# A change to a kernel

A Trainium2 kernel in raw Bass. Each change is traced through the code before it is run; then its result is given, and at the end why.

## The inputs

From the reference program:

~~~python
D_MODEL = 1024
BATCH = 1
SEQ = 512
DEPTH = 2
DEC_BATCH = 8
DEC_SEQ = 8
PAST_LEN = 4096
PAGE_SIZE = 128
N_MIXERS = 2
N_MLSTM = (DEPTH + 1) // 2
N_S5 = DEPTH // 2
M_HEADS = 8
QK_DIM = D_MODEL // 2
V_DIM = D_MODEL
DK = QK_DIM // M_HEADS
DV = V_DIM // M_HEADS
MLSTM_CHUNK = 64
IN_COLS = 2 * QK_DIM + 2 * V_DIM + 2 * M_HEADS
S5_GROUP = 16
S5_GROUPS = D_MODEL // S5_GROUP
S5_STATE = 64
DT_MIN = 0.001
DT_MAX = 0.1
D_FF = 4 * D_MODEL
EPS = 1e-6
kernel_name = "mlstm_s5_hybrid_decode_step"
~~~

The reference program's inputs, by name, type and shape:

~~~text
x_prompt: float32 [1, 512, 1024]
x_sample: float32 [8, 8, 1024]
state_mlstm_C: float32 [1, 8, 8, 64, 128]
state_mlstm_n: float32 [1, 8, 8, 64]
state_mlstm_m: float32 [1, 8, 8]
state_s5_re: float32 [1, 8, 64, 64]
state_s5_im: float32 [1, 8, 64, 64]
norm_mix_g: float32 [2, 1024]
norm_ffn_g: float32 [2, 1024]
norm_final_g: float32 [1024]
mlstm_w_in: float32 [1, 1024, 3088]
mlstm_b_i: float32 [1, 8]
mlstm_b_f: float32 [1, 8]
mlstm_head_norm_g: float32 [1, 1024]
mlstm_w_out: float32 [1, 1024, 1024]
s5_lambda_re: float32 [1, 64, 64]
s5_lambda_im: float32 [1, 64, 64]
s5_log_dt: float32 [1, 64]
s5_b_re: float32 [1, 64, 64, 16]
s5_b_im: float32 [1, 64, 64, 16]
s5_c_re: float32 [1, 64, 16, 64]
s5_c_im: float32 [1, 64, 16, 64]
s5_d: float32 [1, 1024]
s5_w_glu: float32 [1, 1024, 2048]
ffn_w_up: float32 [2, 1024, 4096]
ffn_w_down: float32 [2, 4096, 1024]
~~~

## The kernel

This version passes the check below. Parts that the changes do not touch are left out, as marked.

~~~python
from contextlib import ExitStack
import numpy as np
import concourse.bass as bass
from concourse import mybir
ALU = mybir.AluOpType
ACT = mybir.ActivationFunctionType
F32 = mybir.dt.float32
F32R = mybir.dt.float32r
P = 128
D = 1024
KT = D // P
B = 8
T = 8
TS = B * T
L = 512
N = TS + L
HN = N // 2
COLS = N // T
# ... lines 19 to 27 left out
SP = 64
GP = G // 2
# ... lines 30 to 73 left out
def build(nc, x_prompt, x_sample, st_C, st_n, st_m, st_re, st_im, g_mix, g_ffn, g_fin, w_in, b_i, b_f,
# ... lines 75 to 78 left out
    d_u = nc.dram_tensor("d_u", (T, GC, G, COLS), F32, kind="Internal").ap()
    d_y = nc.dram_tensor("d_y", (D, T, COLS), F32, kind="Internal").ap()
# ... lines 81 to 86 left out
    with ctx:
# ... lines 88 to 125 left out
        with ExitStack() as mixer:
# ... lines 127 to 137 left out
            Kblk = sb("Kblk", [TS, 2, B, DK], stack=mixer)
# ... lines 139 to 143 left out
            MB = sb("MB", [TS, B], stack=mixer)
# ... lines 145 to 152 left out
        with ExitStack() as s5_mem:
            EC = sb("EC", [P, GP, SP], stack=s5_mem)
            ES = sb("ES", [P, GP, SP], stack=s5_mem)
# ... lines 156 to 161 left out
            h0 = sb("h0", [P, 2, B, GP], stack=s5_mem)
# ... lines 163 to 171 left out
            with ExitStack() as buf_mem:
                buf_mem.enter_context(nc.sbuf_tensor("rbuf_tbuf", [P, 2, N], F32))
                hB = sb("hB", [P, 8, HN], stack=buf_mem)
            rowsel = ptmp[:, 0, 0:11 * GC]
            with ExitStack() as s5_run:
# ... lines 177 to 180 left out
                Hst = sb("Hst", [P, 2, 2, 4, COLS + 1], stack=s5_run)
                hP = sb("hP", [P, 2, GP], stack=s5_run)
                R2 = sb("R2", [P, COLS], stack=s5_run)
# ... lines 184 to 195 left out
        with ExitStack() as s5_a:
            U2 = sb("U2", [P, G, COLS], stack=s5_a)
# ... lines 198 to 201 left out
        hN = unat[:, 4, 0:2 * B * GP].rearrange("p (r b g) -> p r b g", r=2, b=B)
# ... lines 203 to 214 left out
        ps = ctx.enter_context(nc.psum_tensor("ps", [P, 8, 512], F32))
        def halves(ap):
            return ap.rearrange("p (n c) -> p n c", n=2)
        def steps(ap):
            return ap.rearrange("p (t b) -> p b t", t=T)
        def blocks(ap):
            return ap.rearrange("p (b t) -> p b t", t=T)
        pair_raw = (raw1[:], raw[:].rearrange("p s k c -> p (s k c)").rearrange("p (k c) -> p k c", c=2 * P))
        raw1_slabs = raw1[:].rearrange("p k c -> p (k c)").rearrange("p (s k c) -> p s k c", s=2, k=KT)
        def up_raw(slab):
            return raw1_slabs[:, behind(slab)] if behind(slab) in (0, 1) else raw[:, slab % 2]
        def quads(p):
            r = pair_raw[p % 2]
            return [r[:, 4 * k:4 * k + 4, m * P:(m + 1) * P] for m in range(2) for k in range(2)]
        def raw1_loads(p, extra=0):
            f, j = divmod(p, PAIRS_F)
            return 16 * (4 * f + j // 2 + 1 + extra)
        def pair_loads(p):
            return 16 * (p // 2 + 1) if p % 2 else raw1_loads(p)
        def two(w):
            return w.rearrange("p (h k) c -> p h k c", h=2)
        def slab_ps(s):
            return ps[:, 2 * s:2 * s + 2, 0:HN]
        def sems(names):
            return [ctx.enter_context(nc.semaphore(n)) for n in names.split()]
        (x_in, vec_in, lam_in, craw_in, nrow_in, gate_in, b_in, st5_in) = sems(
            "x_in vec_in lam_in craw_in nrow_in gate_in b_in st5_in")
        (dve_step, act_step, pool_step) = sems(
            "dve_step act_step pool_step")
        (const_done, xt_done, x_ready, vec_pe, vec_ready, lam_pe, lam_act, lam_dve, craw_pe, craw_ready) = sems(
            "const_done xt_done x_ready vec_pe vec_ready lam_pe lam_act lam_dve craw_pe craw_ready")
        (whi_done, w_ready, slab_done) = sems(
            "whi_done w_ready slab_done")
        (sq_done, sq0_done, sq7_done, acc_done, xhi_done, xg_ready, stat_done, rms_done, R_ready) = sems(
            "sq_done sq0_done sq7_done acc_done xhi_done xg_ready stat_done rms_done R_ready")
        (scaled, squared, hhi_done, hid_ready) = sems(
            "scaled squared hhi_done hid_ready")
        (gate_pe, gate_act, am_ready, q4_clear, q4_ready, m_ready, dec_rhs, tk_pe, ex_ready) = sems(
            "gate_pe gate_act am_ready q4_clear q4_ready m_ready dec_rhs tk_pe ex_ready")
        (att_const, kv_done, kv_act, kv_dve, osig_act, osig_ready, us_done, us_arg, us_exp, es_ready) = sems(
            "att_const kv_done kv_act kv_dve osig_act osig_ready us_done us_arg us_exp es_ready")
        (ub_out, s_done, exp_done, p1_done, p_done, p_masked) = sems(
            "ub_out s_done exp_done p1_done p_done p_masked")
        (qblk_ready, ncol_ready, pv3_done, pv_done, ot3_act, ot_act, ot_ready, ssq_done, ms_ready, rstd_ready, htok_ready,
         ht_done, hf_ready) = sems(
            "qblk_ready ncol_ready pv3_done pv_done ot3_act ot_act ot_ready ssq_done ms_ready rstd_ready htok_ready ht_done "
            "hf_ready")
        (kws_ready, upa_done, upb_done, cb_done, c_new, n_pe, n_rows) = sems(
            "kws_ready upa_done upb_done cb_done c_new n_pe n_rows")
        (bb_done, pool_pre, taps_done, kt_act, taps_set, taps_out, h0_act) = sems(
# ... lines 265 to 272 stand in the diff
            "fin_pe fin_act fin_ready xf_ready yt_done y_act y_dve y_out out_done")
        (pair_sums, hid_sums, x_added) = sems(
            "pair_sums hid_sums x_added")
        blk_in, ub_in, raw_in, ps_free, c_in, c_out, y2_out = (
            [ctx.enter_context(nc.semaphore(f"{n}{s}")) for s in range(2)]
            for n in ("blk_in", "ub_in", "raw_in", "ps_free", "c_in", "c_out", "y2_out"))
        u2_in = [ctx.enter_context(nc.semaphore(f"u2_in{j}")) for j in range(4)]
        mt_in = [ctx.enter_context(nc.semaphore(f"mt_in{j}")) for j in range(4)]
        u_out = yn_in = [ctx.enter_context(nc.semaphore(f"u_out_yn_in{k}")) for k in range(KT)]
        class Steps:
            def __init__(self, eng, own):
                self.eng, self.own, self.n = eng, own, 0
            def link(self, ins):
                self.n += 1
                ins.then_inc(self.own, 1)
                self.eng.wait_ge(self.own, self.n)
        def load_slab(sp, base, j, src):
            s = base % 2
            if base >= 2:
                sp.wait_ge(w_ready, split_no(base) - 2 + 2 * j)
            sp.dma_start(raw[:, s], src).then_inc(raw_in[s], 16)
        def split_hi(act, base, j):
            s = base % 2
            if base >= 2:
                act.wait_ge(slab_done, product_no(base) - 2 + 2 * j)
            act.wait_ge(raw_in[s], 16 * raw_no(base) + 16 * j)
            nc.scalar.activation(whi[:, s], raw[:, s], ACT.Copy).then_inc(whi_done, 1)
        def split_lo(dve, base, j):
            s = base % 2
            dve.wait_ge(whi_done, split_no(base) + 2 * j)
            nc.vector.tensor_tensor(wlo[:, s], raw[:, s], whi[:, s].bitcast(F32),
                                    ALU.subtract).then_inc(w_ready, 1)
        def product(pe, base, j, rhs, ready=None, ks=range(KT)):
            s = base % 2
            hi, lo = rhs
            if 0 in ks:
                pe.wait_ge(w_ready, split_no(base) + 2 * j)
                if base >= 2:
                    pe.wait_ge(ps_free[s], base // 2 + j)
            for k in ks:
                if ready:
                    pe.wait_ge(ready[0], ready[1] + k + 1)
                for n, (w, a) in enumerate(((whi, hi), (whi, lo), (wlo, hi))):
                    for c in range(2):
                        last = nc.tensor.matmul(ps[:, 2 * s + c, 0:HN], w[:, s, k, :],
                                                a[:, k, c * HN:(c + 1) * HN],
                                                start=(k == 0 and n == 0), stop=(k == KT - 1 and n == 2))
            if KT - 1 in ks:
                last.then_inc(slab_done, 1)
# ... lines 322 to 374 left out
        A2 = ps[:, 0].rearrange("p (r q c) -> p r q c", r=2, q=4)
        R2P = ps[:, 1, 0:COLS]
# ... lines 377 to 383 left out
        def _(sp):
# ... lines 385 to 393 left out
            with nc.allow_non_contiguous_dma(reason="80 numbers"):
                sp.dma_start(gs[:, M0:M0 + B], st_m[0].rearrange("b h -> h b")).then_inc(gate_in, 16)
# ... lines 396 to 434 left out
            with nc.allow_non_contiguous_dma(reason="72 numbers"):
                sp.dma_start(s_m[0].rearrange("b h -> h b"), gs[:, MPT:MPT + B]).then_inc(out_done, 16)
                sp.dma_start(p_m[0].rearrange("b h -> h b"), gs[:, MPT + B:MPT + B + 1]).then_inc(out_done, 16)
# ... lines 438 to 522 left out
            def load_u(j):
                for k in (2 * j, 2 * j + 1):
                    sp.wait_ge(u_out[k], 16 * T)
                g = slice(16 * j, 16 * j + 16)
                sp.dma_start(U2[:, g, :], d_u.rearrange("i c g b -> (i c) g b")[:, g]).then_inc(u2_in[j], 16)
            def store_u(k):
                sp.wait_ge(u_ready, k + 1)
                for i in range(T):
                    t = T - 1 - i
                    sp.dma_start(d_u[i, :, 8 * k:8 * k + 8].rearrange("c g b -> g c b"),
                                 unat[:, k % 6, t * COLS:(t + 1) * COLS]).then_inc(u_out[k], 16)
# ... lines 534 to 558 left out
            def store_y(n, steps):
                first, last = Y_GROUPS[n][0], Y_GROUPS[n][-1]
                sp.wait_ge(yev_ready, last + 1)
# ... lines 562 to 609 left out
        def _(pool):
# ... lines 611 to 630 left out
            own.link(nc.gpsimd.affine_select(out=MB[:], in_=MB[:], compare_op=ALU.is_ge, fill=0.0, base=0,
                                             pattern=[[-T, B]], channel_multiplier=1))
            own.link(nc.gpsimd.affine_select(out=MB[:], in_=MB[:], compare_op=ALU.is_ge, fill=0.0, base=T - 1,
                                             pattern=[[T, B]], channel_multiplier=-1))
            own.link(nc.gpsimd.tensor_copy(Msk[:].rearrange("s (b t) -> s b t", b=B),
                                           MB[:].unsqueeze(2).to_broadcast([TS, B, T])))
# ... lines 637 to 654 left out
            def keys(h):
# ... lines 656 to 663 left out
                nc.gpsimd.tensor_tensor(Kblk[:, s], Kws[0:TS, s, 0, :].unsqueeze(1).to_broadcast([TS, B, DK]),
                                        MB[:].unsqueeze(2).to_broadcast([TS, B, DK]), ALU.mult).then_inc(kws_ready, 1)
# ... lines 666 to 737 left out
                g = slice(4 * k, 4 * k + 4)
                c = [cT[:, ri, g, :].unsqueeze(2).to_broadcast([P, 4, T + 1, GC]) for ri in range(2)]
                a = [PW[:, v, :, g].rearrange("p j g -> p g j").unsqueeze(3).to_broadcast([P, 4, T + 1, GC]) for v in range(3)]
                tmp = [ptmp[:, i].rearrange("p (g j c) -> p g j c", g=4, c=GC) for i in range(2)]
                t = nc.gpsimd.tensor_tensor
                t(tmp[0], c[0], a[0], ALU.mult)
                own.link(t(tmp[1], c[1], a[1], ALU.mult))
                own.link(t(CA[:, 0, g], tmp[0], tmp[1], ALU.subtract))
                t(tmp[0], c[0], a[2], ALU.mult)
                own.link(t(tmp[1], c[1], a[0], ALU.mult))
                own.link(t(CA[:, 1, g], tmp[0], tmp[1], ALU.subtract))
            def gains(k, tmp=gtmp[:]):
                g = slice(4 * k, 4 * k + 4)
                v = [bb[:, ri, g, :].unsqueeze(2).to_broadcast([P, 4, T, GC]) for ri in range(2)]
                a = [PW[:, ri, 0:T, g].rearrange("p j g -> p g j").unsqueeze(3).to_broadcast([P, 4, T, GC]) for ri in range(2)]
                gs = gains_by[k % 2]
                re, im, tmp = (t.rearrange("p g (j c) -> p g j c", c=GC) for t in (gs[:, 0], gs[:, 1], tmp))
                t = nc.gpsimd.tensor_tensor
                if k:
                    pool.wait_ge(gs_ready, k)
                if k >= 2:
                    pool.wait_ge(gt_done, k - 1)
                t(re, v[0], a[0], ALU.mult)
                own.link(t(tmp, v[1], a[1], ALU.mult))
                own.link(t(re, re, tmp, ALU.subtract))
                t(im, v[0], a[1], ALU.mult)
                own.link(t(tmp, v[1], a[0], ALU.mult))
                t(im, im, tmp, ALU.add).then_inc(gs_ready, 1)
            gains(0, braw_row.rearrange("p (q c) -> p q c", q=4))
            pool.wait_ge(slab_done, product_no(PLAIN[1] + 7))
            own.link(nc.gpsimd.memset(bblk[:], 0.0))
            own.link(nc.gpsimd.memset(ktap[:, :, 0:PAD], 0.0))
            for g2 in range(2):
                hf = slice(g2 * SP, (g2 + 1) * SP)
                last = nc.gpsimd.tensor_copy(bblk[hf, :, :, g2, :], bb[hf])
            last.then_inc(bb_done, 1)
            pool.wait_ge(bb_done, 1)
            pool.wait_ge(hid_ready, HID0[1] - KT)
            gains(1)
            gains(2)
            pool.wait_ge(kt_act, 2)
            own_tap = ktap[:, :, PAD:PAD + GC]
            nc.gpsimd.tensor_tensor(own_tap, own_tap, dterm, ALU.add).then_inc(taps_set, 1)
            own.link(nc.gpsimd.memset(rowsel, 0.0))
            nc.gpsimd.memset(rowsel[:, 7 * GC:8 * GC], 1.0).then_inc(row_sel, 1)
            square_sums(pool, 2)
            pool.wait_ge(r2_pe, 1)
            own.link(nc.gpsimd.memset(Hst[:, :, :, :, B:B + 1], 0.0))
            nc.gpsimd.memset(rho[:, :, :, 0:1], 0.0).then_inc(s5_set, 1)
# ... lines 787 to 792 stand in the diff
            tmp = [GS[:, i // 2, 2 * (i % 2):2 * (i % 2) + 2, :].rearrange("p a b -> p (a b)").rearrange("p (b g) -> p b g", b=B)
                   for i in range(4)]
            cmul(tmp[2], tmp[3], a8, (h0[:, 0], h0[:, 1]), tmp)
            for ri in range(2):
                last = nc.gpsimd.tensor_tensor(hN[:, ri], hN[:, ri], tmp[2 + ri], ALU.add)
                if not ri:
                    own.link(last)
            last.then_inc(pool_pre, 1)
            pool.wait_ge(pool_pre, 1)
            square_sums(pool, 3)
            squares = hB[:].rearrange("p (s h) c -> p s (h c)", h=2)
            pool.wait_ge(sq0_done, KT + 2)
            nc.gpsimd.tensor_tensor(acc[:], squares[:, 0], squares[:, 1], ALU.add).then_inc(acc_done, 1)
            for k in range(2, 6):
                pool.wait_ge(sq0_done, KT + 1 + k)
                pool.wait_ge(acc_done, ACC0[4] + k - 1)
                nc.gpsimd.tensor_tensor(acc[:], acc[:], squares[:, k % 4], ALU.add).then_inc(acc_done, 1)
        @block.scalar
        def _(act):
            own = Steps(act, act_step)
            act.dma_start(lg[:, 0, :], lam_re[0].rearrange("(a b) p -> a (b p)", b=2)).then_inc(lam_in, 16)
            act.dma_start(lg[:, 1, :], lam_im[0].rearrange("(a b) p -> a (b p)", b=2)).then_inc(lam_in, 16)
            act.dma_start(dt2[:, 0, :], log_dt[0].rearrange("(a b) -> a b", b=2)).then_inc(lam_in, 16)
            for v, a in ((V_MIX0, g_mix), (V_FFN0, g_ffn), (V_HEAD, g_head), (V_SKIP, s5_d)):
                n = a.shape[0] * KT
                act.dma_start(vrow[v * KT:v * KT + n, :], a.rearrange("v (k p) -> (v k) p", p=P)).then_inc(vec_in, 16)
            act.dma_start(vrow[V_FIN * KT:(V_FIN + 1) * KT, :], g_fin.rearrange("(k p) -> k p", p=P)).then_inc(vec_in, 16)
            act.wait_ge(lam_in, 48)
            nc.scalar.activation(dt2[:, 1, :], dt2[:, 0, :], ACT.Exp).then_inc(lam_act, 1)
            act.wait_ge(lam_dve, 1)
            nc.scalar.activation(lg[:, 4, :], lg[:, 2, :], ACT.Exp)
            nc.scalar.activation(lg[:, 16, :], lg[:, 2, :], ACT.Exp, scale=float(T)).then_inc(lam_act, 1)
            act.wait_ge(lam_dve, 2)
            nc.scalar.activation(lg[:, 10:12, :], lg[:, 7:9, :], ACT.Sin).then_inc(lam_act, 1)
            split_hi(act, 0, 0)
            act.wait_ge(vec_ready, 1)
            for k in range(KT):
                prep_hi(act, k, 0, 0, 0, V_MIX0)
                nc.scalar.activation(sq0[k], x[:, k], ACT.Square).then_inc(sq0_done, 1)
                if k == 3:
                    split_hi(act, 1, 0)
            rms(act, 0)
            split_hi(act, 2, 0)
            split_hi(act, 3, 0)
            split_hi(act, 4, 0)
            act.wait_ge(gate_pe, 1)
            gz = halves(gw[:, GT1, :])
            act.wait_ge(gate_in, 48)
            own.link(nc.scalar.activation(gz, ps[0:8, 6:8, 0:HN], ACT.Abs, bias=gs[:, BF:BF + 1]))
# ... lines 842 to 846 left out
            nc.scalar.activation(gs[:, DEC:DEC + B], gs[:, DEC:DEC + B], ACT.Exp).then_inc(gate_act, 1)
# ... lines 848 to 854 left out
            nc.scalar.activation(TK[0:TS, 0, :], ps[0:TS, 4, 0:P], ACT.Copy)
            own.link(nc.scalar.activation(TK[:, 1:5, :], ps[:, 5, :].rearrange("p (i c) -> p i c", i=NB), ACT.Copy))
            nc.scalar.activation(EX[:], TK[:, :, 32:P], ACT.Exp).then_inc(ex_ready, 1)
            own.link(nc.scalar.activation(dcy[0:DK], ps[0:DK, 6, 0:64].rearrange("p (h b c) -> p h b c", h=H, c=2)[:, :, :, 0], ACT.Copy))
            nc.scalar.activation(dcy[DK:P], ps[DK:P, 6, 0:64].rearrange("p (h b c) -> p h b c", h=H, c=2)[:, :, :, 1],
                                 ACT.Copy).then_inc(ex_ready, 1)
# ... lines 861 to 868 left out
            for i in range(0, 12, 2):
                act.wait_ge(kv_done, i + 1)
                r = 2 * (i % 4)
                if i < 4:
                    nc.scalar.activation(Ktok[:, 1:5, i, :], ps[:, r, :].rearrange("p (i c) -> p i c", i=NB), ACT.Copy)
                    nc.scalar.activation(Ktok[0:TS, 0, i, :], ps[0:TS, r + 1, 0:P], ACT.Copy).then_inc(kv_act, 1)
                else:
                    nc.scalar.activation(Vtok[:, 1:5, i - 4, 0:DV], ps[:, r, :].rearrange("p (i c) -> p i c", i=NB), ACT.Copy)
                    nc.scalar.activation(Vtok[0:TS, 0, i - 4, 0:DV], ps[0:TS, r + 1, 0:P], ACT.Copy).then_inc(kv_act, 1)
# ... lines 878 to 886 left out
            def head_hi(h):
                act.wait_ge(hf_ready, h + 1)
                nc.scalar.activation(hid_hi[:, h], qkvo[:, 16 + h], ACT.Copy).then_inc(hhi_done, 1)
# ... lines 890 to 894 left out
            for h in range(H + 1):
# ... lines 896 to 904 left out
                if h < H:
# ... lines 906 to 908 left out
                    nc.scalar.activation(OT[:, 1:4, :], ps[:, 4, 0:3 * E1].rearrange("p (i c) -> p i c", i=3),
                                         ACT.Copy).then_inc(ot3_act, 1)
                    act.wait_ge(pv_done, h + 1)
                    nc.scalar.activation(OT[:, 4, :], ps[:, 5, 0:E1], ACT.Copy)
                    nc.scalar.activation(Is[:], ps[0:TS, 5, 2 * E1:3 * E1], ACT.Copy, scale=EX[0:TS, 0, 64 + h:65 + h]).then_inc(ot_act, 1)
# ... lines 914 to 916 left out
            nc.scalar.activation(TK[0:32, 0, :], ps[0:32, 6, 256:384], ACT.Copy)
            nc.scalar.activation(TK[0:H, 1, 0:DK], ps[0:H, 7, 0:DK], ACT.Copy).then_inc(n_rows, 1)
# ... lines 919 to 930 left out
            def gains_out(k):
                s = k % 2
                act.wait_ge(gt_done, k + 1)
                if k >= 2:
                    act.wait_ge(v_done, k - 1)
                elif k == 1:
                    for t in (2, 3):
                        act.wait_ge(u_out[t], 16 * T)
                nc.scalar.activation(GT[s].rearrange("p (r q) c -> p r (q c)", r=2), ps[:, GB[k]:GB[k] + 2, :],
                                     ACT.Copy).then_inc(gt_ready, 1)
            def plain_act():
                for f in (2, 3):
                    up, down = PLAIN[f - 2], PLAIN[f - 2] + 8
                    with act.Fori(0, 4) as j:
                        for q in range(2):
                            up_act(up + q, j, 8 * f + q + 2 * j)
                            nc.scalar.activation(tile(hid_hi, q + 2 * j), qbuf[:], ACT.Copy).then_inc(hhi_done, 1)
# ... lines 948 to 956 left out
                nc.scalar.activation(h0[:].rearrange("p r b g -> p (r b g)"), ps[:, 4, :], ACT.Copy).then_inc(h0_act, 1)
                for r in range(2):
                    nc.scalar.activation(ktap[:, 4 * r:4 * r + 4, PAD:TAPS], ps[:, 6 + r, :].rearrange("p (k c) -> p k c", k=4),
                                         ACT.Copy).then_inc(kt_act, 1)
# ... lines 961 to 964 left out
            def up_hi(slab):
# ... lines 966 to 972 left out
                nc.scalar.activation(whi[:, slab % 2], up_raw(slab), ACT.Copy).then_inc(whi_done, 1)
            def a11_hi(p):
# ... lines 975 to 977 left out
                nc.scalar.activation(wx_hi[:, 0], quads(p)[0], ACT.Copy).then_inc(whi_done, 1)
            def s12_hi(p):
# ... lines 980 to 982 left out
                nc.scalar.activation(two(whi[:, 1]), wsum[:, 0:2], ACT.Copy).then_inc(whi_done, 1)
            def s34_hi(p):
# ... lines 985 to 987 left out
                nc.scalar.activation(wx_hi[:, 1:3], wsum[:, 2:4], ACT.Copy).then_inc(whi_done, 1)
            def a2_hi(p):
                b, j = divmod(p, PAIRS_F)
                act.wait_ge(slab_done, pair_product(p - 1, 7) if j else product_no(UP[b] + 7))
                nc.scalar.activation(two(whi[:, 0]), pair_raw[p % 2][:, 4:8].rearrange("p k (m c) -> p m k c", m=2),
                                     ACT.Copy).then_inc(whi_done, 1)
# ... lines 994 to 1001 left out
            def block_act(b):
                l, f = layer(b)
                for e in range(8):
# ... lines 1005 to 1018 left out
                    if e % 2 == 0:
                        if f or kk:
                            act.wait_ge(hid_ready, hid_count(b, kk - 1, 3))
                        nc.scalar.activation(hB[:, 0:2].rearrange("p n c -> p (n c)"), tbuf[:], ACT.Square).then_inc(squared, 1)
                        act.wait_ge(squared, tile_count(b, e))
                        nc.scalar.activation(hB_hi[:, kk, 0], hB[:, 1], ACT.Copy)
                        act.wait_ge(hid_sums, 8 * b + 2 * kk + 1)
                        nc.scalar.activation(hB_hi[:, kk, 3], hB[:, 4], ACT.Copy).then_inc(hhi_done, 1)
                    else:
                        nc.scalar.activation(hB[:, 2:4].rearrange("p n c -> p (n c)"), tbuf[:], ACT.Square).then_inc(squared, 1)
                        act.wait_ge(squared, tile_count(b, e))
                        nc.scalar.activation(hB_hi[:, kk, 1:3], hB[:, 2:4], ACT.Copy).then_inc(hhi_done, 1)
                        act.wait_ge(hid_sums, 8 * b + 2 * kk + 2)
                        nc.scalar.activation(hB_hi[:, kk, 4:7], hB[:, 5:8], ACT.Copy).then_inc(hhi_done, 1)
                    if e == 6:
                        s34_hi(4 * b)
                for j in range(3):
                    p = 4 * b + j + 1
                    a11_hi(p)
                    s12_hi(p)
                    s34_hi(p)
                    a2_hi(p)
                    if b == 5:
                        for k in (2 * j, 2 * j + 1):
                            final_tile(k)
                if b < 5:
                    up_hi(UP[b] + 8)
                    up_hi(UP[b] + 9)
            act.wait_ge(out_done, 16 * 11)
            for s in range(2):
                act.wait_ge(c_out[s], 16 * 3 * 4)
            for b in range(2):
                block_act(b)
            plain_act()
            def y_hi(k):
                act.wait_ge(yn_in[k], 16 * T + 16)
                nc.scalar.activation(blocks(hid_hi[:, k]), steps(yv[k]), ACT.Copy).then_inc(hhi_done, 1)
            act.wait_ge(r2_pe, 1)
            nc.scalar.activation(R2[:], ps[:, 6, 0:COLS], ACT.Sqrt, bias=eps[:, 0:1], scale=1.0 / D).then_inc(r2_act, 1)
            def columns(k):
                g, s = slice(4 * k, 4 * k + 4), k % 2
                if k >= 2:
                    act.wait_ge(hst_ready, k - 1)
                    nc.scalar.activation(hP[:, :, 4 * k - 8:4 * k - 4], Hst[:, s, :, :, COLS], ACT.Copy)
                nc.scalar.activation(rho[:, s, :, 1:SP], s5s[:, MAG8, g].unsqueeze(2).to_broadcast([P, 4, SP - 1]), ACT.Copy)
                if k >= 2:
                    act.wait_ge(sy_done, k - 1)
                nc.scalar.activation(Hst[:, s, :, :, 0:B], h0[:, :, :, g].rearrange("p r b g -> p r g b"),
                                     ACT.Copy).then_inc(cols_ready, 1)
            act.wait_ge(s5_set, 1)
            columns(0)
            columns(1)
# ... lines 1071 to 1076 stand in the diff
                    k = i - 1
                    act.wait_ge(sy_done, k + 1)
                    if k + 2 < KT:
                        columns(k + 2)
                    nc.scalar.activation(U2[:, 8 * k:8 * k + 8, :].rearrange("p (q a) b -> p a q b", a=2),
                                         ps[:, 6:8, 0:4 * COLS].rearrange("p a (q b) -> p a q b", q=4),
                                         ACT.Gelu_apprx_tanh).then_inc(yev_ready, 1)
                    if k == KT - 1:
                        act.wait_ge(yev_ready, KT)
                        for n in range(4, T):
                            act.dma_start(d_y[k * P:(k + 1) * P].rearrange("(g c) t b -> t c g b", c=GC)[n],
                                          U2[n * GC:(n + 1) * GC, 8 * k:8 * k + 8, :]).then_inc(y7_out, 16)
                if i == KT:
                    act.wait_ge(hst_ready, KT)
                    for k in range(KT - 2, KT):
                        last = nc.scalar.activation(hP[:, :, 4 * k:4 * k + 4], Hst[:, k % 2, :, :, COLS], ACT.Copy)
                    last.then_inc(cols_ready, 1)
                for k in Y_TILES.get(i, ()):
                    y_hi(k)
            act.wait_ge(ssend_pe, 1)
            nc.scalar.activation(srow[:].rearrange("p a b -> p (a b)"), ps[:, 4, :], ACT.Copy)
            nc.scalar.activation(prow[:], ps[0:2 * GP, 5, 0:P], ACT.Copy).then_inc(ssend_rows, 1)
            with act.Fori(0, 4) as j:
                for q in range(2):
                    base = I_GLU + 2 * q
                    split_hi(act, base + 2, 2 * j)
                    act.wait_ge(slab_done, product_no(base) + 4 * j)
                    act.wait_ge(ps_free[0], I_GLU // 2 + 1 + q + 2 * j)
                    nc.scalar.activation(halves(gbuf[:]), slab_ps(1), ACT.Tanh, scale=0.5).then_inc(ps_free[1], 1)
                    split_hi(act, base + 3, 2 * j)
                    prep_hi(act, q, j, 3, 2, V_FFN1)
            for b in range(2, 6):
                block_act(b)
            final_tile(6)
            final_tile(7)
            act.wait_ge(fin_pe, 1)
            nc.scalar.activation(fin[0:TS, 0:1], ps[0:TS, 4, 0:1], ACT.Sqrt, bias=eps[0:TS, 0:1], scale=1.0 / D)
            nc.scalar.activation(fin[:, 1:5], ps[:, 4, 2:10:2], ACT.Sqrt, bias=eps[:, 0:1], scale=1.0 / D).then_inc(fin_act, 1)
            act.wait_ge(fin_ready, 1)
            for i in range(5):
                n = TS if i == 0 else P
                act.wait_ge(yt_done, i + 1)
                nc.scalar.activation(finished[i][:, 0:512], ps[0:n, YB[i], :], ACT.Copy, scale=fin[0:n, i:i + 1]).then_inc(y_act, 1)
        @block.vector
        def _(dve):
            own = Steps(dve, dve_step)
            V = nc.vector
            lr, li, lrdt, lidt, mag, t6, t9, t19 = (lg[:, n, :] for n in (0, 1, 2, 3, 4, 6, 9, 19))
            dve.wait_ge(lam_act, 1)
# ... lines 1126 to 1186 left out
            V.tensor_copy(gs[:, MPT:MPT + B], gw[:, MM, T - 1:TS:T])
            V.tensor_copy(gs[:, MPT + B:MPT + B + 1], gw[:, MM, N - 1:N])
            own.link(V.tensor_tensor(u, gw[:, BC, :], gw[:, MM, :], ALU.subtract))
            own.link(V.tensor_tensor(Q4[0:8, :], gw[:, LI, :], gw[:, BC, :], ALU.subtract))
            own.link(V.tensor_tensor(gw[:, GT2, 0:TS].rearrange("h (b t) -> h b t", b=B),
                                     Q4[0:8, 0:TS].rearrange("h (b t) -> h b t", b=B),
                                     u[:, T - 1:TS:T].unsqueeze(2).to_broadcast([8, B, T]), ALU.add))
# ... lines 1194 to 1196 left out
            own.link(V.tensor_tensor(gw[:, GT1, 0:TS].rearrange("h (b t) -> h b t", b=B),
                                     u[:, 0:TS].rearrange("h (b t) -> h b t", b=B),
                                     gs[:, M0:M0 + B].unsqueeze(2).to_broadcast([8, B, T]), ALU.add))
            V.tensor_tensor(gs[:, DEC:DEC + B], u[:, T - 1:TS:T], gs[:, M0:M0 + B], ALU.add).then_inc(m_ready, 1)
# ... lines 1201 to 1245 left out
            V.tensor_tensor(gw[:, LF, 0:64].rearrange("k (h b) -> k h b", h=H),
                            ident[0:8, 0:8].unsqueeze(2).to_broadcast([8, H, B]),
                            gs[:, DEC:DEC + B].unsqueeze(1).to_broadcast([8, H, B]), ALU.mult).then_inc(dec_rhs, 1)
# ... lines 1249 to 1359 left out
            def plain_dve():
# ... lines 1361 to 1376 left out
                for k in range(KT):
# ... lines 1378 to 1383 left out
                    if k >= 6:
                        dve.wait_ge(u_out[k - 6], 16 * T)
# ... lines 1386 to 1491 left out
                        add_product(p, 2)
                    if j == 0:
                        sum_1(p + 1)
                        add_product(p, 3)
                        add_product(p, 4)
                        sum_3(p + 1)
                        a11_lo(p + 1)
                        add_product(p, 5)
                        sum_2(p + 1)
                        add_product(p, 6)
                        sum_4(p + 1)
                        s12_lo(p + 1)
                        continue
                    if j < 3:
                        sum_1(p + 1)
                        sum_3(p + 1)
                    add_product(p, 3)
                    if j < 3:
                        a11_lo(p + 1)
                        sum_2(p + 1)
                    add_product(p, 4)
                    if j < 3:
                        sum_4(p + 1)
                    elif b < 5:
                        up_lo(UP[b] + 8)
                    add_product(p, 5)
                    if j < 3:
                        s12_lo(p + 1)
                    add_product(p, 6)
                add_product(4 * b + 3, 7)
                if b < 5:
                    up_lo(UP[b] + 9)
            for b in range(2):
                block_dve(b)
            plain_dve()
            dve.wait_ge(r2_act, 1)
            V.reciprocal(R2P, R2[:]).then_inc(r2_ready, 1)
            dve.wait_ge(r2_ready, 1)
            def normalised(k):
                dve.wait_ge(u2_in[k // 2], 16)
                u = U2[:, 8 * k:8 * k + 8, :]
                V.tensor_tensor(u, u, R2P.unsqueeze(1).to_broadcast([P, 8, COLS]), ALU.mult).then_inc(un_ready, 1)
            normalised(0)
            normalised(1)
            def states(k):
                g, s = slice(4 * k, 4 * k + 4), k % 2
                c, sn = (e[:, g].unsqueeze(1).to_broadcast([P, 2, 4, SP]) for e in (EC, ES))
                v = ps[:, 4:6, 0:4 * COLS].rearrange("p r (q c) -> p r q c", q=4)
                flat = lambda ap: ap.rearrange("p q c -> p (q c)")
                dve.wait_ge(v_done, k + 1)
# ... lines 1542 to 1551 stand in the diff
                dve.wait_ge(cols_ready, k + 1)
                V.tensor_tensor_scan(flat(A2[:, 1]), flat(rho[:, s]), flat(A2[:, 1]), 0.0, ALU.mult, ALU.add)
                own.link(V.tensor_tensor_scan(flat(A2[:, 0]), flat(rho[:, s]), flat(A2[:, 0]), 0.0, ALU.mult, ALU.add))
                own.link(V.tensor_tensor(rot[:], A2, c, ALU.mult))
                own.link(V.tensor_tensor(A2, A2, sn, ALU.mult))
                if k >= 2:
                    dve.wait_ge(sy_done, k - 1)
                V.tensor_tensor(Hst[:, s, 0, :, B + 1:], rot[:, 1], A2[:, 0], ALU.subtract)
                V.tensor_tensor(Hst[:, s, 1, :, B + 1:], rot[:, 0], A2[:, 1], ALU.add).then_inc(hst_ready, 1)
            def y_lo(k):
                dve.wait_ge(hhi_done, HID0[1] - KT + 1 + k)
                dve.wait_ge(sy_done, 6 if k < 4 else 8)
                V.tensor_tensor(blocks(hid_lo[:, k]), steps(yv[k]), blocks(hid_hi[:, k].bitcast(F32)), ALU.subtract).then_inc(hid_ready, 1)
            dve.wait_ge(s5_set, 1)
            for i in range(KT):
                states(i)
                if i + 2 < KT:
                    normalised(i + 2)
            for i in range(2):
                split_lo(dve, I_GLU + i, 0)
                for k in range(4 * i, 4 * i + 4):
                    y_lo(k)
            with dve.Fori(0, 4) as j:
                for q in range(2):
                    base = I_GLU + 2 * q
                    split_lo(dve, base + 2, 2 * j)
                    dve.wait_ge(ps_free[1], base // 2 + 1 + 2 * j)
                    V.tensor_scalar(sbuf[:], gbuf[:], 1.0, 0.5, ALU.add, ALU.mult).then_inc(sig_done, 1)
                    split_lo(dve, base + 3, 2 * j)
                    dve.wait_ge(sig_done, 1 + q + 2 * j)
                    dve.wait_ge(slab_done, product_no(base) + 1 + 4 * j)
                    V.tensor_tensor(halves(tb2[:]), slab_ps(0), halves(sbuf[:]), ALU.mult).then_inc(glu_done, 1)
                    dve.wait_ge(glu_done, 1 + q + 2 * j)
                    k = q + 2 * j
                    V.tensor_tensor(tile(x, k), tile(x, k), tb2[:], ALU.add).then_inc(ps_free[0], 1)
                    prep_lo(dve, k, 2, V_FFN1)
            for b in range(2, 6):
                block_dve(b)
            last_squares(dve, 4)
            dve.wait_ge(fin_act, 1)
            V.reciprocal(fin[0:TS, 0:1], fin[0:TS, 0:1])
            V.reciprocal(fin[:, 1:5], fin[:, 1:5]).then_inc(fin_ready, 1)
            dve.wait_ge(fin_ready, 1)
            for i in range(5):
                n = TS if i == 0 else P
                dve.wait_ge(yt_done, i + 1)
                V.tensor_scalar(finished[i][:, 512:1024], ps[0:n, YB[i] + 1, :], fin[0:n, i:i + 1], None, ALU.mult).then_inc(y_dve, 1)
        @block.tensor
        def _(pe):
# ... lines 1601 to 1791 left out
            def taps():
                pe.wait_ge(bb_done, 1)
                pe.wait_ge(gt_ready, 1)
# ... lines 1795 to 1806 left out
            def gains_turn(k):
                pe.wait_ge(gs_ready, k + 1)
                if k == 1:
                    pe.wait_ge(kt_act, 2)
                elif k >= 2:
                    pe.wait_ge(gt_ready, k)
# ... lines 1813 to 1815 left out
                last.then_inc(gt_done, 1)
# ... lines 1817 to 1855 left out
                    product(pe, up + 1, 0, xg)
                    with pe.Fori(0, 3) as j:
                        for q in range(2):
                            product(pe, up + 2 + q, j, xg)
                else:
                    with pe.Fori(0, 4) as j:
                        for q in range(2):
                            product(pe, up + q, j, xg)
                for j in range(4):
                    p = 4 * b + j
                    X, Y, Z = (ps[:, b, 0:HN] for b in (4 + p % 2, 6, 7))
                    pe.wait_ge(w_ready, pair_split(p, 1))
                    if p >= 2:
                        pe.wait_ge(x_added, PRODUCTS * (p - 1))
                    if j == 0:
                        for k in range(4):
                            pe.wait_ge(hid_ready, hid_count(b, k, 1))
                            last = quad_product(X, a11, B11, True, (k,))
                        last.then_inc(slab_done, 1)
                    else:
                        quad_product(X, a11, B11, True).then_inc(slab_done, 1)
                    pe.wait_ge(w_ready, pair_split(p, 2))
                    if p:
                        pe.wait_ge(x_added, PRODUCTS * (p - 1) + 6)
                    quad_product(Z, s1, T1, True).then_inc(slab_done, 1)
                    pe.wait_ge(x_added, PRODUCTS * p + 1)
                    if j == 0:
                        quad_product(X, s2, T2, False, range(3), True)
                        pe.wait_ge(w_ready, pair_split(p, 4))
                        quad_product(Y, a12, B21, True, range(3))
                        pe.wait_ge(x_added, PRODUCTS * p + 2)
                        quad_product(Z, s4, B22, False, range(3), True)
                        pe.wait_ge(hid_ready, hid_count(b, 3, 3))
                        quad_product(X, s2, T2, False, (3,), True).then_inc(slab_done, 1)
                        quad_product(Y, a12, B21, False, (3,)).then_inc(slab_done, 1)
                    else:
                        quad_product(X, s2, T2, False, range(4), True).then_inc(slab_done, 1)
                        pe.wait_ge(w_ready, pair_split(p, 4))
                        quad_product(Y, a12, B21, True).then_inc(slab_done, 1)
                    pe.wait_ge(x_added, PRODUCTS * p + 3)
                    quad_product(X, s3, T3, False, range(4), True).then_inc(slab_done, 1)
                    quad_product(Z, s4, B22, False, (3,) if j == 0 else range(4), True).then_inc(slab_done, 1)
                    pe.wait_ge(x_added, PRODUCTS * p + 5)
                    quad_product(X, a22, T4, False, range(4), True).then_inc(slab_done, 1)
            for b in range(2):
                block_pe(b)
            plain_pe()
            def block_sums(k):
                s = k % 2
# ... lines 1905 to 1910 stand in the diff
                        for g2 in range(2):
                            hf = slice(g2 * SP, (g2 + 1) * SP)
                            last = nc.tensor.matmul(ps[hf, 4 + ri, q * COLS:(q + 1) * COLS], GT[s][:, 4 * ri + q, hf],
                                                    U2[:, 8 * k + 2 * q + g2, :], start=True, stop=True)
                last.then_inc(v_done, 1)
            def keep_busy(n):
                for _ in range(n):
                    nc.tensor.transpose(ps[:, 7, 4 * COLS:4 * COLS + P], ident[:], ident[:])
            def own_taps(k):
                if k:
                    pe.wait_ge(yev_ready, k)
                keep_busy(FILL.get(k, 0))
                pe.wait_ge(mt_in[k // 2], 16 * T)
                for q in range(4):
                    for g2 in range(2):
                        for hf in (slice(0, 64), slice(64, P)):
                            nc.tensor.matmul(ps[hf, 6 + g2, q * COLS:(q + 1) * COLS], taps_of[k][:, 2 * q + g2, hf],
                                             U2[:, 8 * k + 2 * q + g2, :], start=(q == 0), stop=False, skip_group_check=True)
            def state_taps(k):
                s = k % 2
                pe.wait_ge(hst_ready, k + 1)
                pe.wait_ge(cols_ready, k + 1)
                for q in range(4):
                    for ri in range(2):
                        for g2 in range(2):
                            st = slice(g2 * SP, (g2 + 1) * SP)
                            last = nc.tensor.matmul(ps[:, 6 + g2, q * COLS:(q + 1) * COLS],
                                                    CA[st, ri, 4 * k + q, 1:T + 1, :].rearrange("p j c -> p (j c)"),
                                                    Hst[st, s, ri, q, 0:COLS], start=False, stop=(ri == 1 and q == 3), skip_group_check=True)
                last.then_inc(sy_done, 1)
            pe.wait_ge(acc_done, ACC0[3])
            pe.wait_ge(row_sel, 1)
            pe.wait_ge(gt_ready, 2)
            for a in (acc, R):
                if a is R:
                    pe.wait_ge(sq7_done, 1)
                for i in range(T):
                    hf, c = slice(i // 4 * 64, i // 4 * 64 + 64), (7 - i % 4) * GC
                    last = nc.tensor.matmul(ps[hf, 6, 0:COLS], rowsel[:, c:c + 64], a[:, T - 1 - i::T],
                                            start=(i % 4 == 0 and a is acc), stop=(i % 4 == 3 and a is R))
            last.then_inc(r2_pe, 1)
            pe.wait_ge(ps_free[0], I_GLU // 2 + 1)
            pe.wait_ge(ps_free[1], I_GLU // 2)
            pe.wait_ge(h0_act, 1)
            pe.wait_ge(r2_act, 1)
            keep_busy(14)
            for i in range(KT + 1):
                if i < KT:
                    block_sums(i)
# ... lines 1960 to 1972 left out
            pe.wait_ge(cols_ready, KT + 1)
            for i in range(4):
                nc.tensor.transpose(ps[:, 4, i * P:(i + 1) * P], hN[:, i // 2].rearrange("p b g -> p (b g)")[:, i % 2 * P:(i % 2 + 1) * P], ident[:])
# ... lines 1976 to 2017 left out
_OUTS = [(1, L, D), (B, T, D), (1, 1, H, DK, DV), (1, 1, H, DK), (1, 1, H), (1, 1, G, SP), (1, 1, G, SP),
         (1, B, H, DK, DV), (1, B, H, DK), (1, B, H), (1, B, G, SP), (1, B, G, SP)]
# ... lines 2020 to 2033 left out
~~~

## The check

Each version is built for the chip and then run in the instruction-level simulator with its race detector on. The run must end, and the outputs must be finite and agree with the reference within bounds. A version can fail by a data race, a semaphore race, a deadlock, NaN or inf, wrong values, a read of memory that it has not written, or a refusal by the build. The simulator fills memory that was never written with NaN and refuses most reads of bytes that still belong to an earlier tile. The race detector takes semaphore waits and drains, with what follows from them, as order. Queue order serves between TensorE's matmuls and transposes, except in the row-tile case below; on another engine it does not order a compute instruction's write after an earlier compute instruction's read, whatever the distance. It also counts as data races, when nothing orders them, two engines on one PSUM bank and 32-partition quadrant, reads included; two matmuls from different row tiles of one tiling mode into one bank and quadrant; and two Pool instructions in which different Q7 cores both read or both write the same 16 partitions, the cores being counted from each operand's start partition. A wait on an engine's compute instruction covers its earlier compute instructions. Most reads of SBUF or PSUM bytes last written under another tensor's name are refused, padding included.

## Change 1, to the kernel above

~~~diff
--- before.py
+++ after.py
@@ -265,8 +265,8 @@
             "bb_done pool_pre taps_done kt_act taps_set taps_out h0_act")
         (u_ready, y7_out, row_sel, r2_pe, r2_act, r2_ready, un_ready) = sems(
             "u_ready y7_out row_sel r2_pe r2_act r2_ready un_ready")
-        (s5_set, gs_ready, gt_done, gt_ready, v_done, h_ready, cols_ready, hst_ready, sy_done, yev_ready) = sems(
-            "s5_set gs_ready gt_done gt_ready v_done h_ready cols_ready hst_ready sy_done yev_ready")
+        (s5_set, gs_ready, gt_done, gt_ready, v_done, h_ready, cols_ready, hst_ready, sy_done, yev_ready, hn_act) = sems(
+            "s5_set gs_ready gt_done gt_ready v_done h_ready cols_ready hst_ready sy_done yev_ready hn_act")
         (ssend_pe, ssend_rows, sig_done, glu_done) = sems(
             "ssend_pe ssend_rows sig_done glu_done")
         (fin_pe, fin_act, fin_ready, xf_ready, yt_done, y_act, y_dve, y_out, out_done) = sems(
@@ -787,6 +787,7 @@
             for k in range(3, KT):
                 gains(k)
             pool.wait_ge(h_ready, KT)
+            pool.wait_ge(hn_act, KT)
             pool.wait_ge(gt_done, KT)
             pool.wait_ge(gs_ready, KT)
             a8 = [PW[:, ri, T:T + 1, :].to_broadcast([P, B, GP]) for ri in range(2)]
@@ -1071,6 +1072,13 @@
             split_hi(act, I_GLU, 0)
             split_hi(act, I_GLU + 1, 0)
             for i in range(KT + 1):
+                if i < KT:
+                    v = ps[:, 4:6, 0:4 * COLS].rearrange("p r (q c) -> p r q c", q=4)
+                    if i == 0:
+                        act.wait_ge(u_out[4], 16 * T)
+                    act.wait_ge(v_done, i + 1)
+                    nc.scalar.activation(hN[:, :, :, 4 * i:4 * i + 4].rearrange("p r b g -> p r g b"), v[:, :, :, 0:B],
+                                         ACT.Copy).then_inc(hn_act, 1)
                 if 0 < i < KT - 1:
                     gains_out(i + 1)
                 if i:
@@ -1542,10 +1550,7 @@
                 if k:
                     dve.wait_ge(hst_ready, k)
                 V.tensor_tensor(rot[:], v[:, :, :, B:COLS], c, ALU.mult)
-                V.tensor_tensor(A2, v[:, :, :, B:COLS], sn, ALU.mult)
-                if k == 0:
-                    dve.wait_ge(u_out[4], 16 * T)
-                V.tensor_copy(hN[:, :, :, g].rearrange("p r b g -> p r g b"), v[:, :, :, 0:B]).then_inc(h_ready, 1)
+                V.tensor_tensor(A2, v[:, :, :, B:COLS], sn, ALU.mult).then_inc(h_ready, 1)
                 dve.wait_ge(h_ready, k + 1)
                 V.tensor_tensor(A2[:, 1], rot[:, 0], A2[:, 1], ALU.add)
                 own.link(V.tensor_tensor(A2[:, 0], rot[:, 1], A2[:, 0], ALU.subtract))
@@ -1905,6 +1910,7 @@
                 pe.wait_ge(gt_ready, k + 1)
                 if k:
                     pe.wait_ge(h_ready, k)
+                    pe.wait_ge(hn_act, k)
                 pe.wait_ge(un_ready, k + 1)
                 for q in range(4):
                     for ri in range(2):
~~~

### Trace

1. The diff, hunk by hunk.
 - Semaphore list: adds `hn_act`.
 - Pool: adds `pool.wait_ge(hn_act, KT)` after `pool.wait_ge(h_ready, KT)`, ahead of the `hN` update.
 - ScalarE, head of each trip `i < KT`: forms `v` on `ps[:, 4:6, 0:4 * COLS]`, on trip 0 waits `u_out[4]` for 128, waits `v_done >= i + 1`, copies `v[:, :, :, 0:B]` to `hN[..., 4i:4i+4]` and increments `hn_act`.
 - VectorE `states(k)`: drops the `u_out[4]` wait and the `hN` copy. `h_ready` moves to the second product, `V.tensor_tensor(A2, v[:, :, :, B:COLS], sn, ALU.mult)`.
 - TensorE `block_sums(k)`: for `k > 0`, adds `pe.wait_ge(hn_act, k)`.

2. Sizes. N = 64 + 512 = 576, COLS = 72, B = 8, KT = 8, 4*COLS = 288. Each `v` plane takes 288 fp32, 1152 bytes of a 2 KiB bank, so `v` lies in banks 4 and 5 over 128 partitions, all four quadrants. Columns 0:8 of each 72 go to ScalarE and 8:72 to VectorE. The elements are disjoint; the banks and quadrants are the same.

3. Does the next overwrite of `v` wait for both readers? On trip 1, `block_sums(1)` waits `h_ready >= 1` and `hn_act >= 1`. The first comes from VectorE's second product of trip 0. "A wait on an engine's compute instruction covers its earlier compute instructions" brings in the `rot` product. The second comes from ScalarE's copy of trip 0. On trip 4 both values are 4 and on trip 7 both are 7. The rewrite is ordered behind both readers, so this question closes on the added PE line.

4. Is the `hN` slot safe to write? `hN` is `unat[:, 4, 0:2 * B * GP]`, and slot `k % 6 = 4` is stored by `store_u(4)` with eight DMAs of 16 on `u_out[4]`. ScalarE now waits `16 * T = 128` before its first copy, which is the full count for those eight DMAs. Later trips follow on the same queue behind that wait. `u_out` is also `yn_in`, whose later loads raise the same semaphore. Those loads concern y tiles, produced after `yev_ready` increments that ScalarE makes in later trips, so they cannot fill this wait of trip 0. The loads themselves are left out.

5. Does Pool see the whole of `hN`? ScalarE makes eight copies, groups 0:4 up to 28:32, and GP = 32 with G = 64. `pool.wait_ge(hn_act, KT)` waits for 8, after which Pool adds `tmp[2 + ri]` to `hN`. The writer moved and the wait moved with it. Closed.

6. Can the new waits form a cycle? ScalarE trip 0 needs `v_done >= 1`, from `block_sums(0)`, which needs `gt_ready >= 1` and `un_ready >= 1` and no `hn_act`. Trip 1 needs `v_done >= 2`; `block_sums(1)` needs `gt_ready >= 2`, given before the loop since PE already waits `gt_ready, 2` ahead of the R2 matmuls, `h_ready >= 1`, and `hn_act >= 1` from trip 0. Trip 4 needs `v_done >= 5`; `block_sums(4)` needs `gt_ready >= 5`, which `gains_out(4)` gives in ScalarE trip 3, and `hn_act >= 4` from trip 3. Trip 7 needs `gt_ready >= 8`, from `gains_out(7)` in trip 6. The rest of PE's loop body (lines 1960 to 1972) is left out, but `yev_ready, k` in `own_taps(k)` and `sy_done, k + 1` on ScalarE fit a PE that issues `block_sums(i)` first in its trip. No cycle appears in the printed lines.

7. Is the new ScalarE operand legal? ScalarE may read PSUM in fp32 and write SBUF. Both sides are [128, 2, 4, 8] after the rearrange, the shape that the removed `tensor_copy` used. The Trainium skill's PSUM page gives ScalarE PSUM read access. The output steps inside the partition only. Nothing objectionable here.

8. Now the two readers against each other. VectorE in `states(0)`: `dve.wait_ge(v_done, k + 1)` with value 1, then (for `k` only) `hst_ready`, then `V.tensor_tensor(rot[:], v[:, :, :, B:COLS], c, ALU.mult)` and the `A2` product, both reading banks 4 and 5. ScalarE in trip 0: `act.wait_ge(u_out[4], 16 * T)`, `act.wait_ge(v_done, 1)`, then the copy reading banks 4 and 5. What keeps the copy and the two products apart?

9. Candidate from VectorE to ScalarE: `h_ready`. It is waited for by PE in `block_sums(1)`, by Pool, and by VectorE itself. ScalarE's trip 0 has no wait on it between `v_done` and the copy. `u_out[4]` comes from DMAs of `store_u(4)`, and those do not depend on `states(0)`.

10. Candidate from ScalarE to VectorE: `hn_act`. It is waited for by Pool and PE only. `dve.wait_ge(cols_ready, k + 1)` stands after both `v` reads, and for k = 0 is met by `columns(0)`, issued before the loop and so before the copy. It orders nothing here.

11. A middle trip, k = 4: VectorE waits `v_done >= 5` and `hst_ready >= 4`, the latter its own increment from `states(3)`. ScalarE waits `v_done >= 5` after finishing trip 3. Both are released by the same `last.then_inc(v_done, 1)`. Trip 7 has the same form with 8. There is therefore a pair of unordered accesses on every trip.

12. Does disjointness of columns excuse it? By the Trainium skill's PSUM page, two different engines on one bank and 32-partition quadrant collide whichever bytes they touch, a ScalarE read with a VectorE read included. The check counts the same thing as a data race, reads included. Before the change the copy sat on the VectorE queue with the products, so all reads of `v` were by one engine.

13. `A2` and `R2P` are in banks 0 and 1, apart from banks 4 and 5; the conflict stands on `v` alone. The ScalarE reads of banks 6 and 7 for `U2` follow `sy_done` as before.

14. Weighing. The `hN` hand-over, the overwrite of `v`, and the wait graph hold. The fault is certain as a missing order: from trip 0, ScalarE's copy and VectorE's products read banks 4 and 5 in all quadrants, released by the same `v_done` with no edge either way. Values would still be right in a plain simulation, so the forecast is that the race detector reports a PSUM bank conflict.

Verdict before the run: it fails with a data race (chance of passing: 4 in 100).

### Result

The version failed with a data race.

~~~text
PsumBankConflict: PSUM bank conflict (core 0): Activation READ(ps) and the earlier DVE READ(ps) both use PSUM bank 4, partitions 0-31, and nothing orders them: the earlier instruction is DVE instruction #673 and engine Activation is only synchronized with DVE instructions through #670.
Prior Instruction I-4294 : DVE TensorTensor out=[dt.float32@ps_set:[[4096, 128], [1, 512]]] in=[dt.float32@ps_set+2056:[[4096, 128], [512, 2], [72, 4], [1, 64]], dt.float32@ES_set:[[2048, 128], [0, 2], [1, 256]]] op=AluOpType.mult  update:S[h_ready]++1
Current Instruction I-2172 : ACT Activation wait:S[v_done]>=1 out=[dt.float32@unat_set+2304:[[3456, 128], [256, 2], [1, 4], [32, 8]]] in=[dt.float32@ps_set+2048:[[4096, 128], [512, 2], [72, 4], [1, 8]], 0, 1, 0] func=ActivationFunctionType.Copy  update:S[hn_act]++1
~~~

## Trying a fix

Steps 9 to 12 found this fault. The message is trip 0: Activation I-2172 waits only `v_done` >= 1, while DVE #673 (I-4294, the `A2` product that raises `h_ready`) also reads bank 4; Activation is synchronized only through DVE #670. A repair has to order ScalarE's copy behind that product on every trip.

~~~diff
--- before.py
+++ after.py
@@ -1078,4 +1078,5 @@
                         act.wait_ge(u_out[4], 16 * T)
                     act.wait_ge(v_done, i + 1)
+                    act.wait_ge(h_ready, i + 1)
                     nc.scalar.activation(hN[:, :, :, 4 * i:4 * i + 4].rearrange("p r b g -> p r g b"), v[:, :, :, 0:B],
                                          ACT.Copy).then_inc(hn_act, 1)
~~~

`h_ready` at `i + 1` covers both VectorE products of the trip, and VectorE reads `v` again only after the next `v_done`, which PE gives behind `hn_act`. So both directions are ordered. The new risk is a cycle: `states(i)` needs `cols_ready` up to `i` before its products, and ScalarE gives that by trip `i - 2`, so none shows. What remains is the left-out PE lines and the banks in `GB`. Chance of passing: 88 in 100.

The patched version passed the check.

The run confirms that no fault is left for the check; the patched version was not run on a chip. The patch cures the fault: all reads of `v` by the two engines are now ordered, and the copy stays on ScalarE. It gives up the overlap of that copy with VectorE's two products. "A repair has to order ScalarE's copy behind that product" is too strict: ordering both VectorE products behind the copy would separate these reads as well.

## Why change 1 failed

The deciding rule is in the check's description and on the Trainium skill's PSUM page: two engines on one bank and quadrant with nothing to order them conflict, reads and disjoint columns included. Before the change, `V.tensor_copy(hN...)` sat on VectorE with the products, so one engine made all these reads.

On a chip. The skill page measured ScalarE-read with VectorE-read raising `PSUM_COLLISION` on 20 of 20 executes, readers mostly getting wrong data. This kernel on a chip: not run.

The trace in hindsight. Steps 8 to 12 decided it, and they hold. The counts in steps 2 to 6 (288 columns, 128 for `u_out[4]`, `gt_ready` 5 and 8) recompute correctly. The patched version, which keeps all the changed lines, settles for the check the doubts about the `hN` slot, the wait graph and the ScalarE operand. Steps 4 and 6 leaned in part on left-out lines (the `yn_in` loads and the rest of the PE loop), and said so.

To carry over. When a read of PSUM moves from one engine's queue to another's, list the other engines' reads and writes on the same bank and quadrant, and look for an order between them and the moved read, by a wait directly or through a third engine, since one shared producer semaphore releases both and disjoint columns do not help.
